# A change to a kernel

A Trainium2 kernel in Tile. Each change is traced through the code before it is run; then its result is given, and at the end why.

## The inputs

From the reference program:

~~~python
D_MODEL = 1024
BATCH = 1
SEQ = 1024
DEPTH = 1
DEC_BATCH = 8
DEC_SEQ = 1
PAST_LEN = 2048
PAGE_SIZE = 128
MIX_WIDTH = 2 * D_MODEL
SSD_WIDTH = MIX_WIDTH // 2
SSD_HEAD_DIM = 64
SSD_HEADS = SSD_WIDTH // SSD_HEAD_DIM
SSD_GROUPS = 4
SSD_HEADS_PER_GROUP = SSD_HEADS // SSD_GROUPS
SSD_STATE = 128
SSD_CHUNK = 128
CONV_W = 4
CONV_DIM = SSD_WIDTH + 2 * SSD_GROUPS * SSD_STATE
ATT_WIDTH = MIX_WIDTH // 4
ATT_HEAD_DIM = 64
ATT_HEADS = ATT_WIDTH // ATT_HEAD_DIM
DILATED_PAIRS = ((128, 1), (512, 4), (2048, 16))
MAX_WINDOW = 2048
ATT_BLOCK = 128
ROPE_THETA = 500000.0
ROPE_DIM = ATT_HEAD_DIM // 4
MEM_LEN = 256
CROSS_WIDTH = MIX_WIDTH // 4
CROSS_HEADS = 4
CROSS_HEAD_DIM = CROSS_WIDTH // CROSS_HEADS
NORM_EPS = 1e-6
N_IN = 2 * SSD_WIDTH + 2 * SSD_GROUPS * SSD_STATE + SSD_HEADS + 4 * ATT_WIDTH + 2 * CROSS_WIDTH
kernel_name = 'hymba_ssd_dilated_swa_memxattn_step'
F32 = jnp.float32
~~~

The reference program's inputs, by name, type and shape:

~~~text
x_prompt: float32 [1, 1024, 1024]
x_sample: float32 [8, 1, 1024]
mem_prompt: float32 [1, 256, 1024]
cache_win_k: float32 [1, 8, 2048, 8, 64]
cache_win_v: float32 [1, 8, 2048, 8, 64]
cache_mem_k: float32 [1, 8, 256, 4, 128]
cache_mem_v: float32 [1, 8, 256, 4, 128]
state_conv: float32 [1, 8, 3, 2048]
state_ssm: float32 [1, 8, 16, 64, 128]
pos_sample: int32 [8, 1]
ln_g: float32 [1, 1024]
w_in: float32 [1, 1024, 6160]
conv_w: float32 [1, 4, 2048]
conv_b: float32 [1, 2048]
dt_bias: float32 [1, 16]
a_log: float32 [1, 16]
d_skip: float32 [1, 16]
ssd_norm_g: float32 [1, 1024]
mem_norm_g: float32 [1, 1024]
w_mem_kv: float32 [1, 1024, 1024]
w_out: float32 [1, 2048, 1024]
final_norm_g: float32 [1024]
~~~

## The kernel

This version passes the check below. Parts that the changes do not touch are left out, as marked.

~~~python
import math
from collections import deque
from contextlib import ExitStack
import numpy as np
import concourse.bass as bass
import concourse.tile as tile
from concourse import mybir
from concourse._compat import with_exitstack
F32 = mybir.dt.float32
F32R = mybir.dt.float32r
I32 = mybir.dt.int32
AF = mybir.ActivationFunctionType
ALU = mybir.AluOpType
AX = mybir.AxisListType
PSUM = bass.MemoryType.PSUM
DRAM = bass.MemoryType.DRAM
P = 128
D = 1024
S = 1024
NB = 8
NT = S // P
KT = D // P
TOK = S + NB
CH = TOK // 3
EPS = 1e-6
BIG = 1.0e30
HUGE = 3.0e38
C_Z, C_X, C_B, C_C, C_DT = 0, 1024, 2048, 2560, 3072
C_Q, C_K, C_V, C_GA, C_QC, C_GC = 3088, 3600, 4112, 4624, 5136, 5648
@with_exitstack
def hybrid_step(ctx: ExitStack, tc: tile.TileContext, i, o):
    nc = tc.nc
    PE, ACT, DVE, POOL, SP = nc.tensor, nc.scalar, nc.vector, nc.gpsimd, nc.sync
    const = ctx.enter_context(tc.tile_pool(name="const", bufs=1))
    dram = ctx.enter_context(tc.tile_pool(name="dram", bufs=1, space=DRAM))
    phase = {}
    def psum_phase(name, **bufs):
        if phase:
            phase["guard"].__exit__(None, None, None)
        phase["guard"] = tc.tile_pool(name="psum" + name, bufs=1, space=PSUM, reuse_waits="tile")
        phase["pool"], phase["bufs"] = phase["guard"].__enter__(), bufs
    def bank(tag, name):
        return phase["pool"].tile([P, 512], F32, tag=tag, name=name, bufs=phase["bufs"][tag])
    psum_phase("A", acc=2, sc=2, tp=2, o=2)
    def load(name, shape, dt=F32, src=None, pool=const):
        t = pool.tile(shape, dt, tag=name, name=name)
        late(SP.dma_start(t, i[name] if src is None else src))
        return t
    hold = []
    def late(ins):
        if hold:
            after(hold[0], ins)
    def as32(ap):
        return ap.bitcast(F32)
    def split(h, l, src, hi=ACT, lo=POOL, mid=None):
        if hi is ACT:
            ACT.copy(h, src)
        else:
            hi.tensor_copy(h, src)
        lo.tensor_tensor(l, src, as32(h), op=ALU.subtract)
    ident = const.tile([P, P], F32, tag="ident", name="ident")
    identr = const.tile([P, P], F32R, tag="identr", name="identr")
    nhalf = const.tile([P, 1], F32, tag="nhalf", name="nhalf")
    POOL.memset(nhalf, -0.5)
    def rstd(out, ss, n, scale, eps):
        POOL.tensor_scalar(out, ss, scale, eps, op0=ALU.mult, op1=ALU.add)
        POOL.tensor_tensor(out, out, nhalf[:n], op=ALU.pow)
    guards = {}
    def open_pool(name, side="left"):
        guards[name] = tc.tile_pool(name=name, bufs=1, side=side, reuse_waits="tile")
        return guards[name].__enter__()
    def close_pool(*names):
        for name in names:
            guards.pop(name).__exit__(None, None, None)
# ... lines 75 to 77 left out
    def add(name, prepare, work, bar=False):
        fill.append([name, prepare, work, None, bar])
    def spend(ns):
        now[0] += ns
        for b in list(background):
            if now[0] >= b[0]:
                wait = next(b[1], None)
                if wait is None:
                    background.remove(b)
                else:
                    b[0] = now[0] + wait
    def ahead(most=2):
        for n, x in enumerate(list(fill)[:most]):
            if x[3] is None and not (n and fill[0][4] and fill[0][0] != "weights"):
                x[3] = (x[1](),)
    def step():
        while item or fill:
            if not item:
                ahead()
                x = fill.popleft()
                item.append((x[0], x[2](*x[3])))
            ns = next(item[0][1], None)
            if ns is not None:
                spend(ns)
                return ns
            finished.add(item.pop()[0])
        return 0
    def until(name):
        while name not in finished:
            if not step():
                assert name in finished, name
    def drain():
        while step():
            pass
    def drive(main, ratio):
        owed = 0.0
        for ns in main:
            owed += -ns if ns < 0 else ns * ratio
            if ns > 0:
                spend(ns)
            while owed > 0:
                ns = step()
                if not ns:
                    owed = 0.0
                owed -= ns
    def later(ns, work):
        background.append([now[0] + ns, work])
    def settle():
        while background:
            b = min(background)
            now[0] = max(now[0], b[0])
            spend(0)
    def product():
        return next(x for x in reversed(nc.cur_bb.bb.instructions) if x.engine == mybir.EngineType.PE)
    def after(product, ins):
        sync = mybir.DependencyInfo(mybir.DependencyClass.Sync, mybir.DependencyReason.DATA)
        tc.add_manual_dep(ins.ins, product.name, sync, reason="pace")
    small = ctx.enter_context(tc.tile_pool(name="small", bufs=1))
    sm_ = lambda shape, tag: small.tile(shape, F32, tag=tag, name=tag)
# ... lines 137 to 139 left out
    cat_d = dram.tile([2, NT, P, 8, P], F32, tag="cat_d", name="cat_d")
    z_d = dram.tile([8, P, S], F32, tag="z_d", name="z_d")
    w2_ = open_pool("w2", "right")
    hp_ = open_pool("hpool", "right")
    hTh = hp_.tile([P, KT, TOK], F32R, tag="hTh", name="hTh")
    hTl = hp_.tile([P, KT, TOK], F32R, tag="hTl", name="hTl")
# ... lines 146 to 149 left out
    def wpiece(name, src, n, start=None):
        if name in ("k3", "v2", "v3"):
            raw = xp_.tile([P, D], F32, tag="x", name="raw_" + name, bufs=2).rearrange("p (k n) -> p k n", k=2)
        elif name in ("q2", "q3"):
            raw = xp_.tile([P, 4, 512], F32, tag="mth" if name == "q2" else "mtl", name="raw_" + name)[:, :2]
        else:
            raw = wp_.tile([P, 2, 512], F32, tag="raw", name="raw_" + name, bufs=2)
# ... lines 157 to 160 left out
        h = wp_.tile([P, 2, 512], F32R, tag="wh", name="wh_" + name, bufs=5)
        l = wp_.tile([P, 2, 512], F32R, tag="wl", name="wl_" + name, bufs=5)
        split(h[:, :, :n], l[:, :, :n], raw[:, :, :n], lo=DVE)
        return h, l
    def wslot(name, cols, start=None, pieces=range(4)):
        out = []
        for j in pieces:
            off, src = 0, []
            for c0, n in cols:
                src.append((i["w_in"][256 * j:256 * j + 256, c0:c0 + n], off))
                off += n
            out.append(wpiece(f"{name}{j}", src, off, start))
        return out
    def tok_major(ps, slot, xh, xl, n=512, middle=None):
        for kt in range(KT):
            if kt == KT // 2 and middle:
                middle()
            wh, wl = (t[:, kt % 2, :n] for t in slot[kt // 2])
            PE.matmul(ps, lhsT=xh(kt), rhs=wh, start=(kt == 0), stop=False)
            PE.matmul(ps, lhsT=xh(kt), rhs=wl, start=False, stop=(kt == KT - 1 and not xl))
            if xl:
                PE.matmul(ps, lhsT=xl(kt), rhs=wh, start=False, stop=(kt == KT - 1))
            spend(640.0 if xl else 427.0)
    low = [DVE]
    def fslot(name, c0, n=P, w=None, start=None):
        raw = w2_.tile([P, KT, P], F32, tag="fraw", name="raw_" + name, bufs=2)[:, :, :n]
        load = SP.dma_start(raw, (i["w_in"] if w is None else w)[:, c0:c0 + n].rearrange("(k p) n -> p k n", p=P))
        if start:
            after(start, load)
        h = w2_.tile([P, KT, P], F32R, tag="fwh", name="wh_" + name, bufs=2)[:, :, :n]
        l = w2_.tile([P, KT, P], F32R, tag="fwl", name="wl_" + name, bufs=2)[:, :, :n]
        split(h, l, raw, lo=low[0])
        return h, l
    q_d = dram.tile([S, 512], F32, tag="q_d", name="q_d")
    def gain(name, pool):
        t = pool.tile([P, D], F32, tag="gain", name=name)
        SP.dma_start(t, i[name].unsqueeze(0).to_broadcast([P, D]))
        return t
    def norm_T(pool, name, src, n, g, dh, dl):
        x = pool.tile([P, D], F32, tag="x", name="x_" + name, bufs=2)[:n]
        SP.dma_start(x, src)
        sq = pool.tile([P, D], F32, tag="xsq", name="xsq_" + name)[:n]
        ss = pool.tile([P, 1], F32, tag="ss", name="ss_" + name, bufs=2)[:n]
        ACT.activation(sq, x, AF.Square, accum_out=ss)
        rs = pool.tile([P, 1], F32, tag="rs", name="rs_" + name, bufs=2)[:n]
# ... lines 206 to 216 left out
    def gain_of(name):
        def get():
            if name not in gains:
                gains[name] = gain(name, xp_)
            return gains[name]
        return get
    norms = {}
    def norm_start(T):
        if T in range(NT + 1):
            cs = slice(T * P, T * P + P) if T < NT else slice(S, TOK)
            src = i["x_prompt"][cs] if T < NT else i["x_sample"]
            high, low = (hTh[:, :, cs], hTl[:, :, cs]) if T < NT else (hTs[:, :, :NB], hTs[:, :, NB:])
            norms[T] = norm_T(xp_, f"{T}", src, cs.stop - cs.start, gain_of("ln_g"), high, low)
        elif T in ("m0", "m1"):
            ms = slice(int(T[1]) * P, int(T[1]) * P + P)
            norms[T] = norm_T(xp_, T, i["mem_prompt"][ms], P, gain_of("mem_norm_g"), mth[:, :, ms], mtl[:, :, ms])
        if T in norms:
            next(norms[T])
    def norm_end(T):
        for _ in norms.pop(T, ()):
            pass
    hTs = xc_.tile([P, KT, 2 * NB], F32R, tag="hTs", name="hTs")
# ... lines 239 to 246 left out
    def rope(out, x, n, c, s, eng):
        t = xp_.tile([P, 4, 8, 8], F32, tag="ropet", name="ropet")[:n]
        cb, sb = (v.unsqueeze(1).to_broadcast([n, 8, 8]) for v in (c, s))
        x1, x2 = x[:, :, 0:8], x[:, :, 8:16]
        eng.tensor_tensor(t[:, 0], x1, cb, op=ALU.mult)
        eng.tensor_tensor(t[:, 1], x2, sb, op=ALU.mult)
        eng.tensor_tensor(t[:, 2], x2, cb, op=ALU.mult)
        eng.tensor_tensor(t[:, 3], x1, sb, op=ALU.mult)
        eng.tensor_tensor(out[:, :, 0:8], t[:, 0], t[:, 1], op=ALU.subtract)
        eng.tensor_tensor(out[:, :, 8:16], t[:, 2], t[:, 3], op=ALU.add)
    def feature_tile(name, c0, done, m=P, lead=0):
        def work(wh, wl):
            for c in range(3):
                cs = slice(c * CH - (lead if c else 0), (c + 1) * CH)
                ps = bank("acc", f"{name}_{c}")[:m, :cs.stop - cs.start]
                for kt in range(KT):
                    PE.matmul(ps, lhsT=wh[:, kt], rhs=hTh[:, kt, cs], start=(kt == 0), stop=False)
                    PE.matmul(ps, lhsT=wl[:, kt], rhs=hTh[:, kt, cs], start=False, stop=False)
                    PE.matmul(ps, lhsT=wh[:, kt], rhs=hTl[:, kt, cs], start=False, stop=(kt == KT - 1))
                    if kt == KT - 1:
                        done(ps, c, cs)
                    yield 437.0
        add(name, lambda: fslot(name, c0, m), lambda slot: work(*slot))
    def gate(acc, key, kt, gs, name):
        def done(ps, c, cs):
            t = gp_.tile([P, CH], F32, tag="gt", name=f"gt_{name}{c}", bufs=2)
            g = gp_.tile([P, CH], F32, tag="gg", name=f"gg_{name}{c}", bufs=3)
# ... lines 274 to 284 left out
    def z_tile(f):
        zs_ = []
        def done(ps, c, cs):
            if c == 0:
                zs_.append(gp_.tile([P, S], F32, tag="z", name=f"z{f}"))
            z = zs_[0]
            t = gp_.tile([P, CH], F32, tag="gt", name=f"tz{f}{c}", bufs=2)
            ACT.activation(t, ps, AF.Tanh, scale=0.5)
            n = min(cs.stop, S) - cs.start
            DVE.scalar_tensor_tensor(z[:, cs.start:cs.start + n], t[:, :n], 1.0, ps[:, :n], op0=ALU.add, op1=ALU.mult)
            if n < CH:
                DVE.scalar_tensor_tensor(zs[:, f], t[:, n:], 1.0, ps[:, n:], op0=ALU.add, op1=ALU.mult)
                SP.dma_start(z_d[f], z)
        feature_tile(f"z{f}", C_Z + P * f, done)
    def sample_attention(b_, name, H, sets, q_rows, rows_k, rows_v, scale, new, out):
        hd, R = 512 // H, NB * H
        t_ = lambda shape, tag, bufs=1: b_.tile(shape, F32, tag=tag, name=tag + name, bufs=bufs)
        wide = lambda tag, bufs: b_.tile([P, 512], F32, tag=tag, name=tag + name, bufs=bufs)
# ... lines 303 to 313 left out
        W = sets * P + (NB if new else 0)
# ... lines 315 to 362 left out
        def load_v(n):
            if n < len(order):
                g, s_, c = order[n]
                tiles[n] = wide("kt", 5)
                SP.dma_start(tiles[n], rows_v(4 * g + c, s_))
# ... lines 368 to 397 left out
    CS = 128 ** -0.5
# ... lines 399 to 401 left out
    def sample_cross(b_):
        qc_d = dram.tile([NB, 512], F32, tag="qc_d", name="qc_d")
        tp = bank("tp", "qcT")
        for c in range(4):
            PE.transpose(tp[:NB, c * P:(c + 1) * P], qcs[:, c], ident)
        qcr = b_.tile([NB, 512], F32, tag="qcr", name="qcr")
        DVE.tensor_copy(qcr, tp[:NB])
        SP.dma_start(qc_d, qcr)
        mem = lambda a: lambda b, s_: a[b, s_ * P:(s_ + 1) * P]
        yield from sample_attention(b_, "m", 4, 2, qc_d, mem(ck), mem(cv), CS, None, oXs)
    def samples():
        yield from sample_attention(sa_, "w", 8, 3, qs_d, win(wk), win(wv), 0.125, (o["win_k_s"], o["win_v_s"], 3.0), oAs)
        while "qc3" not in finished:
            yield 1000.0
        yield from sample_cross(sa_)
    qs_d = dram.tile([NB, 512], F32, tag="qs_d", name="qs_d")
    mth = xp_.tile([P, KT, 256], F32R, tag="mth", name="mth")
    mtl = xp_.tile([P, KT, 256], F32R, tag="mtl", name="mtl")
    def join(out, ps, low):
        DVE.tensor_copy(out[:2 * NB], ps[:2 * NB])
        SP.dma_start(low, out[NB:2 * NB])
        DVE.tensor_tensor(out[:NB], out[:NB], low, op=ALU.add)
    def token_tile(name, T, out, row, middle=None):
# ... lines 425 to 427 left out
        t = xp_.tile([P, 512], F32, tag="qkv", name=f"{name}sb{T}", bufs=2)
# ... lines 429 to 431 left out
        else:
            tok_major(ps[:2 * NB], slot, lambda kt: hTs[:, kt], None)
            join(t, ps, xp_.tile([P, D], F32, tag="xsq", name=f"{name}low")[:NB, :512])
# ... lines 435 to 441 left out
    def memory_tile(f, slot):
        wh, wl = slot
        ps = bank("acc", f"mem{f}")[:, :256]
        for kt in range(KT):
            PE.matmul(ps, lhsT=wh[:, kt], rhs=mth[:, kt], start=(kt == 0), stop=False)
            PE.matmul(ps, lhsT=wl[:, kt], rhs=mth[:, kt], start=False, stop=False)
            PE.matmul(ps, lhsT=wh[:, kt], rhs=mtl[:, kt], start=False, stop=(kt == KT - 1))
        t = xp_.tile([P, 512], F32, tag="qkv", name=f"mkv{f}", bufs=2)[:, :256]
        DVE.tensor_copy(t, ps)
        SP.dma_start(o["mem_k" if f < 4 else "mem_v"][:, f % 4], t)
        spend(2600.0)
    def next_norm(T):
        def middle():
            norm_start(T + 2)
            norm_end(T + 1)
            if T + 1 == NT:
                for k, t in enumerate((hTh, hTl)):
                    POOL.tensor_copy(t[:, :, S:], hTs[:, :, k * NB:(k + 1) * NB])
        return middle
# ... lines 461 to 464 left out
    posf = xc_.tile([NB, 1], F32, tag="posf", name="posf")
    DVE.tensor_copy(posf, pos)
    ang = xc_.tile([NB, 8], F32, tag="ang", name="ang")
    DVE.tensor_scalar(ang, inv, posf, None, op0=ALU.mult)
    turn = xc_.tile([NB, 8], F32, tag="turn", name="turn")
    turni = xc_.tile([NB, 8], I32, tag="turni", name="turni")
# ... lines 471 to 473 left out
    red = xc_.tile([NB, 8], F32, tag="red", name="red")
# ... lines 475 to 479 left out
    for sign in (1.0, -1.0):
        over = xc_.tile([NB, 8], F32, tag=f"over{sign}", name="over")
# ... lines 482 to 484 left out
    sin_s = xc_.tile([NB, 8], F32, tag="sin_s", name="sin_s")
    cos_s = xc_.tile([NB, 8], F32, tag="cos_s", name="cos_s")
    halfpi = xc_.tile([NB, 1], F32, tag="halfpi", name="halfpi")
    POOL.memset(halfpi, math.pi / 2)
    ACT.activation(sin_s, red, AF.Sin)
    neg = xc_.tile([NB, 8], F32, tag="neg", name="neg")
# ... lines 491 to 501 left out
    selr = small.tile([P, 16], F32R, tag="selr", name="selr")
# ... lines 503 to 538 left out
    mkh = cp_.tile([P, 4, 256], F32R, tag="mkh", name="mkh")
    mkl = cp_.tile([P, 4, 256], F32R, tag="mkl", name="mkl")
    mvh = cp_.tile([P, 2, 4, P], F32R, tag="mvh", name="mvh")
    mvl = cp_.tile([P, 2, 4, P], F32R, tag="mvl", name="mvl")
    q_c, cacc = {}, {}
    def q_tile(c):
        def done(ps, n, cs):
            if n == 0:
                q_c[c] = [cp_.tile([P, S], F32R, tag=t, name=f"{t}{c}", bufs=3) for t in ("qch", "qcl")]
            qh, ql = q_c[c]
            e = min(cs.stop, S) - cs.start
            split(qh[:, cs.start:cs.start + e], ql[:, cs.start:cs.start + e], ps[:, :e], lo=DVE)
            if e < CH:
                DVE.tensor_copy(qcs[:, c], ps[:, e:])
        feature_tile(f"qc{c}", C_QC + P * c, done)
    def cross_attention():
        units = [(c, b, t) for c in range(4) for b in range(2) for t in range(2)]
        ps, pts, N = {}, {}, len(units)
        for n in range(N + 3):
            if n < N:
# ... lines 559 to 562 left out
                mx = cp_.tile([P, 3, 2], F32, tag="cmx", name=f"cmx{n}", bufs=4)
                p = ps[n] = cp_.tile([P, 2, 256], F32, tag="cp", name=f"cp{n}", bufs=3)
                for k in range(2):
                    T = 4 * b + 2 * t + k
# ... lines 567 to 578 left out
            if 2 <= n < N + 2:
# ... lines 580 to 584 left out
                pts[n - 2] = [cp_.tile([P, 2, 256], F32R, tag=x, name=f"{x}{n}", bufs=2) for x in ("cpth", "cptl")]
                split(*pts[n - 2], tp, lo=DVE)
                yield 436.0
            if n >= 3:
# ... lines 589 to 597 left out
                if t == 1:
                    if b == 0:
                        cacc[c] = ca_.tile([P, S], F32, tag="cacc", name=f"cacc{c}", bufs=4)
# ... lines 601 to 606 left out
    for f in range(8):
        t = cp_.tile([P, 256], F32, tag="mkr", name=f"mkr{f}", bufs=2)
# ... lines 609 to 634 left out
    selw, wts = ap_.tile([P, 8, P], F32R, tag="selw", name="selw"), ap_.tile([P, 3, P], F32R, tag="wts", name="wts")
    stage = ap_.tile([P, 8, P], F32, tag="att", name="selw_raw")
# ... lines 637 to 639 left out
    ml_d = dram.tile([4, 96, P], F32, tag="ml_d", name="ml_d")
    aacc = {}
    kl, halves = [], [slice(64 * h, 64 * h + 64) for h in range(2)]
    for h in range(2):
        kl.append(ap_.tile([P, S], F32R, tag=f"kl{h}", name=f"kl{h}"))
        POOL.memset(as32(kl[h][halves[1 - h]]), 0.0)
    raw_qk, qk = {}, {}
    def load_qk(hp, c):
        hs = slice(hp * P, (hp + 1) * P)
        raw_qk[hp, c] = [ap_.tile([P, 4, 2, 64], F32, tag=t, name=f"{t}_{hp}{c}", bufs=2) for t in ("qt", "kt")]
        for t, src in zip(raw_qk[hp, c], (q_d, o["win_k"])):
            SP.dma_start(t, src[512 * c:512 * c + 512, hs].rearrange("(c p) (h d) -> p c h d", p=P, h=2))
    def split_qk(hp, c):
        qt, kt = raw_qk.pop((hp, c))
        qs4 = ap_.tile([P, 4, 4, 64], F32R, tag="qs4", name=f"qs4_{hp}{c}")
        ks4 = ap_.tile([P, 4, 2, 2, 64], F32R, tag="ks4", name=f"ks4_{hp}{c}")
        kls = ap_.tile([P, 4, 2, 64], F32R, tag="kls", name=f"kls_{hp}{c}")
        ACT.copy(qs4[:, :, 0:4:3], qt)
        POOL.tensor_tensor(qs4[:, :, 1:3], qt, as32(qs4[:, :, 0:4:3]), op=ALU.subtract)
        ACT.copy(ks4.rearrange("p c h t d -> p (c h) t d"),
                 kt.rearrange("p c h d -> p (c h) d").unsqueeze(2).to_broadcast([P, 8, 2, 64]))
        POOL.tensor_tensor(kls, kt, as32(ks4[:, :, :, 0]), op=ALU.subtract)
        qk[hp, c] = qs4, ks4, kls
    def window_attention(hp):
        hs = slice(hp * P, (hp + 1) * P)
        big = lambda tag, dt=F32, bufs=1: ap_.tile([P, S], dt, tag=tag, name=f"{tag}_{hp}", bufs=bufs)
# ... lines 666 to 695 left out
        v1, v2, v3 = (ap_.tile([P, 8, P], F32, tag=f"v{n}", name=f"v{n}_{hp}") for n in range(3))
# ... lines 697 to 700 left out
        ml = ap_.tile([P, 2, 2, 3, 8], F32, tag="ml", name=f"ml_{hp}")
        acc = ap_.tile([P, 8, 3, P], F32, tag="acc", name=f"acc_{hp}")
# ... lines 703 to 715 left out
        def scores(n):
            nonlocal ob
            if n < N:
# ... lines 719 to 725 left out
                for h in range(2):
                    p = ps[n, h] = ap_.tile([P, 256], F32, tag="p", name=f"p_{hp}{n}{h}", bufs=7)
# ... lines 728 to 733 left out
        def transposed(n):
            nonlocal ob
            if 3 <= n < N + 3:
                k = len(units[n - 3][5])
                tp = bank("tp", f"pT_{hp}{n}").rearrange("p (h k) -> p h k", h=2)
                pt = pts[n - 3] = ap_.tile([P, 2, 256], F32, tag="pt", name=f"pt_{hp}{n}", bufs=3)
# ... lines 740 to 780 left out
    def merge(hp, ml, acc):
        tp = bank("tp", f"mlT_{hp}")
        PE.transpose(tp[:96, :P], ml.rearrange("p a h r u -> p (a h r u)"), ident)
        mlT = ap_.tile([96, P], F32, tag="mlT", name=f"mlT_{hp}", bufs=1)
        DVE.tensor_copy(mlT, tp[:96, :P])
        SP.dma_start(ml_d[hp], mlT)
        rb = ap_.tile([16, 2, 3, P], F32, tag="rb", name=f"rb_{hp}", bufs=1)
# ... lines 788 to 793 left out
        mm = ap_.tile([16, P], F32, tag="mm", name=f"mm_{hp}", bufs=1)
        wt = ap_.tile([16, 3, P], F32, tag="wt", name=f"wt_{hp}", bufs=1)
# ... lines 796 to 814 left out
        aacc[hp] = ap_.tile([P, S], F32, tag="att", name=f"att_{hp}")
# ... lines 816 to 827 left out
    def projections(names):
        for name in names.split():
            n = int(name[-1])
            if name[0] == "z":
                z_tile(n)
            else:
                feature_tile(name, C_GA + P * n, gate(aacc, f"att{n}", n, gsA[:, n], f"a{n}"))
# ... lines 835 to 852 left out
    one = lambda shape, tag, dt=F32: sc_.tile(shape, dt, tag=tag, name=tag)
    tmp = lambda shape, tag, dt=F32: dp_.tile(shape, dt, tag=tag, name=tag)
    dtT = zp_.tile([P, TOK], F32, tag="zt", name="dtT", bufs=3)[:32]
# ... lines 856 to 859 left out
    def dt_slot():
        raw = w2_.tile([P, KT, P], F32, tag="fraw", name="raw_dt", bufs=2)[:, :, :16]
        SP.dma_start(raw, i["w_in"][:, C_DT:C_DT + 16].rearrange("(k p) n -> p k n", p=P))
        w = w2_.tile([P, KT, P], F32R, tag="fwh", name="w_dt", bufs=2)[:, :, :32]
        split(w[:, :, :16], w[:, :, 16:], raw, lo=DVE)
        return w
    def dt_raw(w):
        for c in range(3):
            ps = bank("acc", f"dt_{c}")[:32, :CH]
            cs = slice(c * CH, (c + 1) * CH)
            for kt in range(KT):
                PE.matmul(ps, lhsT=w[:, kt], rhs=hTh[:, kt, cs], start=(kt == 0), stop=False)
                PE.matmul(ps, lhsT=w[:, kt], rhs=hTl[:, kt, cs], start=False, stop=(kt == KT - 1))
                yield 290.0
            ACT.copy(dtT[:, cs], ps)
        later(4000.0, dt_work())
# ... lines 876 to 923 left out
    ss_d = dram.tile([4, S], F32, tag="ss_d", name="ss_d")
    rs_d = dram.tile([4, S], F32, tag="rs_d", name="rs_d")
    def conv_tile(ft, pool, key):
        def silu(half):
            xc = xconv[key]
            t = cv_.tile([P, 512], F32, tag="tanh", name=f"th{ft}{half.start}")[:, :half.stop - half.start]
            ACT.activation(t, xc[:, half], AF.Tanh)
            DVE.scalar_tensor_tensor(xc[:, half], t, 1.0, xc[:, half], op0=ALU.add, op1=ALU.mult)
        def last():
            yield 2500.0
            silu(slice(2 * CH, S))
            ready.add(key)
        def done(ps, c, cs):
            if c == 0:
                xconv[key] = pool.tile([P, S], F32, tag=key[0], name=f"xc{ft}")
# ... lines 939 to 952 left out
        def place(ps, c, cs):
            if ft == 7 and c == 2:
                end.append(lambda: done(ps, c, cs))
            else:
                done(ps, c, cs)
            if ft == 7 and c == 0:
                early()
# ... lines 960 to 962 left out
    def conv_group(g):
        pool = (cvA_, cvB_)[g % 2]
        for key, ft in (("xB", 8 + g), ("x0", 2 * g), ("xC", 12 + g), ("x1", 2 * g + 1)):
            conv_tile(ft, pool, (key, g))
    def ssd_group(g):
# ... lines 968 to 970 left out
        for f in (2 * g, 2 * g + 1):
            zt[f] = zp_.tile([P, TOK], F32, tag="zt", name=f"zt{f}", bufs=3)[:, :S]
# ... lines 973 to 980 left out
        for k in range(13):
            ns = 0.0
            if k < 8:
# ... lines 984 to 988 left out
                xds[T] = sp_.tile([P, 4, 64], F32, tag="xdt", name=f"xdt{g}{T}", bufs=8)
                DVE.tensor_tensor(xds[T], x4, bc64(dt[:, T, hs]), op=ALU.mult)
                xes[T] = sp_.tile([P, 4, 64], F32, tag="xdd", name=f"xdd{g}{T}", bufs=3)
                DVE.tensor_tensor(xes[T], x4, bc64(dtd[:, T, hs]), op=ALU.mult)
                bts[T] = sp_.tile([P, P], F32, tag="bt", name=f"bt{g}{T}", bufs=3)
                DVE.tensor_copy(bts[T], tp[:, 256:384])
                ns += 327.0
            if k in (1, 5):
# ... lines 997 to 1001 left out
                cbms[b] = sp_.tile([P, 4, P], F32, tag="cbm", name=f"cbm{g}{b}", bufs=2)
                DVE.tensor_tensor(cbms[b], cbp.rearrange("p (t l) -> p t l", t=4), tri.unsqueeze(1).to_broadcast([P, 4, P]), op=ALU.mult)
                ns += 872.0
            if 2 <= k < 10:
                T = k - 2
                sn = bank("tp", f"sn{g}{T}")[:, :256]
                PE.matmul(sn, lhsT=bts.pop(T), rhs=xes.pop(T).rearrange("p h d -> p (h d)"), start=True, stop=True)
                new = sp_.tile([P, 4, 64], F32, tag="st", name=f"st{g}{T}", bufs=8)
# ... lines 1010 to 1012 left out
                else:
                    stc = sp_.tile([P, 4, 64], F32, tag="stc", name=f"stc{g}{T}")
# ... lines 1015 to 1018 left out
            if k >= 6 and k % 2 == 0:
# ... lines 1020 to 1024 left out
                for n in range(4):
                    T = 4 * b + n
# ... lines 1027 to 1031 left out
                yt = sp_.tile([P, 512], F32, tag="yt", name=f"yt{g}{u}")
# ... lines 1033 to 1037 left out
            if 2 <= k < 10:
# ... lines 1039 to 1042 left out
                m = ms[u] = sp_.tile([P, 4, P], F32, tag="m", name=f"m{g}{u}", bufs=4)
                for T in range(4):
                    ACT.activation(m[:, T], ab[:, cols(T)], AF.Relu, scale=-1.0, bias=acs[:, 4 * b + T, 4 * g + h:4 * g + h + 1])
                cx = cxs[u] = sp_.tile([P, 512], F32, tag="cx", name=f"cx{g}{u}", bufs=4)
# ... lines 1047 to 1054 left out
        so = sp_.tile([P, 256], F32, tag="so", name=f"so{g}", bufs=1)
# ... lines 1056 to 1058 left out
    def group_norm(g, zt):
        sr = zp_.tile([P, 256], F32, tag="sr", name=f"sr{g}", bufs=1)
        for b in range(2):
            sqs = [zp_.tile([P, 512], F32, tag="sq", name=f"sq{g}{b}{f}", bufs=2) for f in range(2)]
# ... lines 1063 to 1073 left out
        rs = zp_.tile([P, 8], F32, tag="rs", name=f"rs{g}", bufs=1)
# ... lines 1075 to 1080 left out
        for b in range(2):
            half = slice(512 * b, 512 * b + 512)
            rb = zp_.tile([P, 512], F32, tag="rsb", name=f"rsb{g}{b}", bufs=1)
# ... lines 1084 to 1097 left out
    raws, cts = {}, {}
    def out_raw(stage, half, q):
        r0 = 1024 * (1 - stage) + 256 * q
        name = f"oraw{stage}{half}{q}"
        if stage and (half or q > 1):
            raw = b_.tile([P, D], F32, tag="oraw", name=name, bufs=3)
        elif (stage, half, q) == (0, 0, 2):
            raw = w2_.tile([P, KT, P], F32, tag="fraw", name=name, bufs=2).rearrange("p k n -> p (k n)")
        else:
            raw = cv_.tile([P, D], F32, tag="oraw", name=name, bufs=2)
        raw = raw.rearrange("p (k n) -> p k n", k=2)
        SP.dma_start(raw, i["w_out"][r0:r0 + 256, 512 * half:512 * half + 512].rearrange("(k p) n -> p k n", p=P))
        return raw
    def out_piece(stage, half, q):
        name = f"{stage}{half}{q}"
        if (stage, half, q) in raws:
            raw = raws.pop((stage, half, q))
        else:
            raw = out_raw(stage, half, q)
        wh = out["ow"].tile([P, 2, 512], F32R, tag="owh", name="owh" + name, bufs=8)
        wl = out["ow"].tile([P, 2, 512], F32R, tag="owl", name="owl" + name, bufs=8)
        split(wh, wl, raw, lo=DVE)
        pieces[half, q] = wh, wl
    def x_raw(stage, T):
        ct = w2_.tile([P, 8, P], F32, tag="fraw", name=f"oct{stage}{T}", bufs=2)
        SP.dma_start(ct, cat_d[stage, T])
        return ct
    def x_split(stage, T, ct):
        xh, xl = (w2_.tile([P, 8, P], F32R, tag=t, name=f"o{t}{stage}{T}", bufs=2) for t in ("fwh", "fwl"))
        split(xh, xl, ct, lo=DVE)
        return xh, xl
    def early():
        ct = x_raw(0, 0)
        for q in range(3):
            raws[0, 0, q] = out_raw(0, 0, q)
        cts[0] = x_split(0, 0, ct)
    def out_chunk(stage, *Ts, fin=None):
        rows = lambda T: P if T < NT else NB
        def prepare():
            x = []
            for T in Ts:
                n = rows(T)
                if T == NT:
                    both = out["ow"].tile([P, 8, 2 * NB], F32R, tag="oxs", name=f"oxs{stage}")
                    xh, xl = both[:, :, :NB], both[:, :, NB:]
                    split(xh, xl, catSs if stage else catAXs, lo=DVE)
                elif T in cts:
                    xh, xl = cts.pop(T)
                else:
                    xh, xl = x_split(stage, T, x_raw(stage, T))
                xt = None
                if stage == 1:
                    xt = fin.tile([P, D], F32, tag="ox", name=f"ox{T}", bufs=2)[:n]
                    SP.dma_start(xt, i["x_prompt"][T * P:T * P + P] if T < NT else i["x_sample"])
                    POOL.tensor_tensor(yo[T][:n], yo[T][:n], xt, op=ALU.add)
                x.append((xh, xl, xt) if T < NT else (both, None, xt))
            return x
        def norm(T, sq):
            n, y = rows(T), yo[T][:rows(T)]
            if T == NT:
                sq = fin.tile([P, D], F32, tag="ox", name="olow", bufs=2)[:n]
                SP.dma_start(sq, yo[T][NB:2 * NB])
                DVE.tensor_tensor(y, y, sq, op=ALU.add)
            ss = fin.tile([P, 2], F32, tag="oss", name=f"oss{T}", bufs=2)[:n]
            for half in range(2):
                hs = slice(512 * half, 512 * half + 512)
                ACT.activation(sq[:, hs], y[:, hs], AF.Square, accum_out=ss[:, half:half + 1])
            POOL.tensor_tensor(ss[:, 0:1], ss[:, 0:1], ss[:, 1:2], op=ALU.add)
            rstd(ss[:, 0:1], ss[:, 0:1], n, 1.0 / D, EPS)
            dst = o["y"][T * P:T * P + n] if T < NT else o["y_s"]
            for cs in (slice(0, 512), slice(512, D)) if T == NT - 1 else (slice(0, D),):
                DVE.scalar_tensor_tensor(y[:, cs], y[:, cs], ss[:, 0:1], fg[:n, cs], op0=ALU.mult, op1=ALU.mult)
                SP.dma_start(dst[:, cs], y[:, cs])
        def work(xs):
            for half in range(2):
                ps = [bank("acc" if T < NT else "sc", f"op{stage}{T}{half}")[:rows(T) if T < NT else 2 * NB] for T in Ts]
                steps = [(kt, n) for kt in range(8) for n in range(len(Ts))]
                steps.sort(key=lambda x: -x[1] if half and Ts[0] else x[1])
                for at, (kt, n) in enumerate(steps):
                    T = Ts[n]
                    if half and at == 8:
                        ahead(1 + (T == NT))
                    wh, wl = (t[:, kt % 2] for t in pieces[half, kt // 2])
                    xh, xl, _ = xs[n]
                    parts = [(xh, wh), (xh, wl)] if T == NT else [(xh, wh), (xh, wl), (xl, wh)] if stage or Ts[0] else [(xh, wh), (xl, wh), (xh, wl)]
                    for j, (x, w) in enumerate(parts):
                        PE.matmul(ps[n], lhsT=x[:, kt], rhs=w, start=(kt == 0 and j == 0), stop=(kt == 7 and j == len(parts) - 1))
                    if kt == 7:
                        m = rows(T) if T < NT else 2 * NB
                        v = yo[T][:m, 512 * half:512 * half + 512]
                        if stage == 0:
                            ACT.copy(v, ps[n])
                        else:
                            DVE.tensor_tensor(v, v, ps[n], op=ALU.add)
                            if half:
                                norm(T, xs[n][2])
                    yield 640.0 if T < NT else 427.0
        add(f"out{stage}{Ts[-1]}", prepare, work, len(Ts) > 1)
    out = {}
    def open_out(_):
        close_pool("hpool")
        out["ow"] = open_pool("ow", "right")
        yo.extend(cvA_.tile([P, D], F32, tag=t, name=f"yo{T}") for T, t in enumerate(("xB", "x0", "xC", "x1")))
        out_chunk(0, 0, 1)
        for T in range(2, N1):
            out_chunk(0, T)
        out_piece(0, 0, 0)
        out_piece(0, 0, 1)
        end.pop()()
        out_piece(0, 0, 2)
        out_piece(0, 0, 3)
        ahead()
        for q in range(4):
            out_piece(0, 1, q)
        cvp = sc_.tile([P, 16, 3], F32, tag="cvp", name="cvp")
        POOL.tensor_copy(cvp, tails[:, :, :3])
        SP.dma_start(o["conv"], cvp)
        for _ in range(8):
            yield 500.0
    for g in range(3):
        conv_group(g + 1)
        if g == 2:
            add("open", lambda: None, open_out, True)
        until(f"conv{9 + g}")
        drive(ssd_group(g), (2.0, 2.0, 2.9)[g])
    xs_d = dram.tile([NB, 1024], F32, tag="xs_d", name="xs_d")
    bc_d = dram.tile([2, NB, 512], F32, tag="bc_d", name="bc_d")
    dt_d = dram.tile([NB, 16], F32, tag="dt_d", name="dt_d")
    def sample_conv():
        all_ = zp_.tile([P, TOK], F32, tag="zt", name="sconv", bufs=3)
        cut = lambda n, k: all_[:, n:n + 16 * NB * k]
        sv, new = (cut(n, 3).rearrange("p (f b k) -> p f b k", f=16, k=3) for n in (0, 384))
        u, t = (cut(n, 1).rearrange("p (f b) -> p f b", f=16) for n in (768, 896))
        SP.dma_start(dt_d, dts)
        SP.dma_start(sv, i["state_conv"])
        POOL.tensor_copy(new[:, :, :, 0:2], sv[:, :, :, 1:3])
        POOL.tensor_copy(new[:, :, :, 2], xsr)
        SP.dma_start(o["conv_s"], new)
        bc = lambda ap: ap.to_broadcast([P, 16, NB])
        DVE.tensor_tensor(u, xsr, bc(cw[:, :, 3:4]), op=ALU.mult)
        DVE.tensor_tensor(u, u, bc(cb.unsqueeze(2)), op=ALU.add)
        for k in range(3):
            DVE.tensor_tensor(t, sv[:, :, :, k], bc(cw[:, :, k:k + 1]), op=ALU.mult)
            DVE.tensor_tensor(u, u, t, op=ALU.add)
        ACT.activation(t, u, AF.Tanh)
        DVE.scalar_tensor_tensor(u, t, 1.0, u, op0=ALU.add, op1=ALU.mult)
        yield 38000.0
        for q in range(4):
            tp = bank("tp", f"xs{q}")
            for k in range(4):
                PE.transpose(tp[:NB, k * P:(k + 1) * P], u[:, 4 * q + k], ident)
            row = cv_.tile([P, 512], F32, tag="tanh", name=f"xrow{q}")[:NB]
            DVE.tensor_copy(row, tp[:NB])
            SP.dma_start(xs_d[:, 512 * q:512 * q + 512] if q < 2 else bc_d[q - 2], row)
            yield 1500.0
        finished.add("sample_conv")
    until("open")
    later(12000.0, sample_conv())
    drive(ssd_group(3), 1.5)
    close_pool("spool", "convB", "scpool")
    def sample_ssm(b_):
        t_ = lambda shape, tag, bufs=1: b_.tile(shape, F32, tag=tag, name=tag, bufs=bufs)
        x, dtc, na, dk = t_([P, 64], "sx"), t_([P, 1], "sdt"), t_([P, 1], "sna"), t_([P, 1], "sdk")
        bt, ct = t_([P, P], "sB"), t_([P, P], "sC")
        while "sample_conv" not in finished:
            yield 500.0
        SP.dma_start(x, xs_d.rearrange("b (h p) -> (b h) p", p=64))
        for t, src in ((bt, bc_d[0]), (ct, bc_d[1])):
            SP.dma_start(t, src.rearrange("b (g n) -> (b g) n", g=4).unsqueeze(1).to_broadcast([32, 4, P]))
        SP.dma_start(dtc, dt_d.rearrange("b (h o) -> (b h) o", o=1))
        SP.dma_start(na, i["a_log"].rearrange("(h o) -> h o", o=1).unsqueeze(0).to_broadcast([NB, 16, 1]))
        SP.dma_start(dk, i["d_skip"].rearrange("(h o) -> h o", o=1).unsqueeze(0).to_broadcast([NB, 16, 1]))
        ACT.activation(na, na, AF.Exp)
        DVE.tensor_tensor(na, na, dtc, op=ALU.mult)
        ACT.activation(na, na, AF.Exp, scale=-1.0)
        y_d = dram.tile([NB, 1024], F32, tag="y_d", name="y_d")
        xd, ys = t_([P, 64], "sxd"), t_([P, 64], "sys")
        DVE.tensor_scalar(xd, x, dtc, None, op0=ALU.mult)
        n8 = 8
        wide, hw, nq = [P, n8, P], {}, 64 // n8
        for k in range(nq + 2):
            while k == 4 and "out11" not in finished:
                yield 500.0
            if k < nq:
                hw[k] = h, w = t_(wide, "sh", 2), t_(wide, "sw", 2)
                r = slice(n8 * k, n8 * k + n8)
                after(product(), SP.dma_start(h, i["state_ssm"][:, r]))
                POOL.tensor_tensor(w, xd[:, r].unsqueeze(2).to_broadcast(wide), bt.unsqueeze(1).to_broadcast(wide), op=ALU.mult)
            if 1 <= k <= nq:
                h, w = hw[k - 1]
                DVE.scalar_tensor_tensor(h, h, na, w, op0=ALU.mult, op1=ALU.add)
                SP.dma_start(o["ssm_s"][:, n8 * (k - 1):n8 * k], h)
                POOL.tensor_tensor(w, h, ct.unsqueeze(1).to_broadcast(wide), op=ALU.mult)
            if k >= 2:
                DVE.tensor_reduce(ys[:, n8 * (k - 2):n8 * (k - 1)], hw.pop(k - 2)[1], axis=AX.X, op=ALU.add)
            yield 5000.0 if k > 3 else 2500.0
        DVE.scalar_tensor_tensor(ys, x, dk, ys, op0=ALU.mult, op1=ALU.add)
        SP.dma_start(y_d.rearrange("b (h p) -> (b h) p", p=64), ys)
        yr = t_([NB, 1024], "yr")
        SP.dma_start(yr, y_d)
        yield 3000.0
        tp = bank("tp", "ysT")
        for k in range(8):
            PE.transpose(tp[:, NB * k:NB * k + NB], yr[:, k * P:(k + 1) * P], ident[:NB, :NB])
        yz, sq = t_([P, 8, NB], "yz"), t_([P, 8, NB], "ysq")
        DVE.tensor_tensor(yz, tp[:, :64].rearrange("p (f b) -> p f b", b=NB), zs, op=ALU.mult)
        DVE.tensor_tensor(sq, yz, yz, op=ALU.mult)
        yield 2000.0
        ps = bank("tp", "yss")
        PE.matmul(ps[:, :64], lhsT=ones, rhs=sq.rearrange("p f b -> p (f b)"), start=True, stop=True)
        rs, ss = t_([P, 4, NB], "yrs"), t_([P, 8, NB], "yss")
        DVE.tensor_copy(ss, ps[:, :64].rearrange("p (f b) -> p f b", b=NB))
        ssv = ss.rearrange("p (g f) b -> p g f b", f=2)
        DVE.tensor_tensor(rs, ssv[:, :, 0], ssv[:, :, 1], op=ALU.add)
        POOL.tensor_scalar(rs, rs, 1.0 / 256, 4 * EPS, op0=ALU.mult, op1=ALU.add)
        POOL.tensor_tensor(rs, rs, nhalf.unsqueeze(2).to_broadcast([P, 4, NB]), op=ALU.pow)
        yzv = yz.rearrange("p (g f) b -> p g f b", f=2)
        DVE.tensor_tensor(yzv, yzv, rs.unsqueeze(2).to_broadcast([P, 4, 2, NB]), op=ALU.mult)
        DVE.tensor_tensor(catSs, yz, ng.unsqueeze(2).to_broadcast([P, 8, NB]), op=ALU.mult)
    op2 = open_pool("op2")
    fg = gain("final_norm_g", op2)
    yo += [op2.tile([P, D], F32, tag=f"yo{T}", name=f"yo{T}") for T in range(N1, NT + 1)]
    b_ = open_pool("bpool")
    for q in range(4):
        raws[1, 0, q] = out_raw(1, 0, q)
    raws[1, 1, 0] = out_raw(1, 1, 0)
    later(0, sample_ssm(b_))
    for Ts in ((4,), (5,), (6,), (NT, 7)):
        out_chunk(0, *Ts)
    def next_weights(_):
        for half in range(2):
            for q in range(4):
                out_piece(1, half, q)
        yield from ()
    add("weights", lambda: None, next_weights, True)
    for Ts in ((0, 1), (2,), (3,), (4,), (5,), (6,), (NT,), (7,)):
        out_chunk(1, *Ts, fin=op2)
    until("out16")
    settle()
    drain()
    close_pool("bpool", "op2", "conv", "convA", "zpool", "ow", "w2")
    phase["guard"].__exit__(None, None, None)
IN_SHAPES = ["x_prompt", "x_sample", "mem_prompt", "cache_win_k", "cache_win_v", "cache_mem_k", "cache_mem_v",
             "state_conv", "state_ssm", "pos_sample", "ln_g", "w_in", "conv_w", "conv_b", "dt_bias", "a_log",
             "d_skip", "ssd_norm_g", "mem_norm_g", "w_mem_kv", "w_out", "final_norm_g"]
OUTS = {
    "y": (S, D), "y_s": (NB, D), "win_k": (S, 512), "win_v": (S, 512), "mem_k": (P, 4, 256), "mem_v": (P, 4, 256),
    "conv": (P, 16, 3), "ssm": (1024, 128), "win_k_s": (NB, 512), "win_v_s": (NB, 512),
    "conv_s": (P, 16, NB, 3), "ssm_s": (P, 64, 128),
}
def feature_tiles(a):
    a = a.reshape(a.shape[:-1] + (a.shape[-1] // P, P))
    return np.ascontiguousarray(np.moveaxis(a, (-1, -2), (0, 1)))
def arrays_in(inp):
    a = {n: np.asarray(inp[n]) for n in IN_SHAPES}
    out = {
        "x_prompt": a["x_prompt"][0], "x_sample": a["x_sample"][:, 0], "mem_prompt": a["mem_prompt"][0],
        "cache_win_k": a["cache_win_k"].reshape(NB, 2048, 512), "cache_win_v": a["cache_win_v"].reshape(NB, 2048, 512),
        "cache_mem_k": a["cache_mem_k"].reshape(NB, 256, 512), "cache_mem_v": a["cache_mem_v"].reshape(NB, 256, 512),
        "state_conv": feature_tiles(a["state_conv"][0]), "state_ssm": a["state_ssm"].reshape(P, 64, 128),
        "pos_sample": a["pos_sample"], "ln_g": a["ln_g"][0], "w_in": a["w_in"][0],
        "conv_w": feature_tiles(a["conv_w"][0]), "conv_b": feature_tiles(a["conv_b"][0]),
        "dt_bias": a["dt_bias"][0], "a_log": a["a_log"][0], "d_skip": a["d_skip"][0],
        "ssd_norm_g": feature_tiles(a["ssd_norm_g"][0]), "mem_norm_g": a["mem_norm_g"][0],
        "w_mem_kv": a["w_mem_kv"][0], "w_out": a["w_out"][0], "final_norm_g": a["final_norm_g"],
    }
    out["dt_bias_p"], out["a_log_p"] = (np.tile(a[n][0], (P, 1)) for n in ("dt_bias", "a_log"))
    out["d_skip_p"] = np.repeat(a["d_skip"][0].reshape(8, 2).T, 64, axis=0)
    inv = (500000.0 ** (-np.arange(8) / 8.0)).astype(np.float32)
    ang = (np.arange(S, dtype=np.float32)[:, None] * inv).astype(np.float64)
    lay = lambda t: np.ascontiguousarray(t.astype(np.float32).reshape(NT, P, 8).transpose(1, 0, 2))
    out["cos"], out["sin"], out["inv"] = lay(np.cos(ang)), lay(np.sin(ang)), inv
    out["ident"] = np.eye(P, dtype=np.float32)
    off = np.arange(P)[:, None] + P - np.arange(256)[None]
    out["mask1"] = np.where((off >= 0) & (off <= P), 0.0, -BIG).astype(np.float32)
    row = np.arange(P)[:, None, None]
    to = np.arange(8)[None, :, None] + 8 * (np.arange(P)[None, None] // 64)
    out["selw"] = 0.5 * ((row == to) | (row == to + 32)).astype(np.float32)
    off = np.arange(P)[:, None] - np.arange(P)[None]
    out["mask3"] = np.where((off >= 0) & (off % 2 == 0), 0.0, -BIG).astype(np.float32)
    row = np.arange(P) % 32
    for H in (8, 4):
        out[f"hmask{H}"] = (row[:, None] == np.arange(512)[None] // (512 // H)).astype(np.float32)
    out["selb"] = (np.arange(P)[:, None] // 32 == np.arange(4)[None]).astype(np.float32)
    out["eyen"] = np.where(np.eye(NB) > 0, 0.0, -BIG).astype(np.float32)
    out["tri"] = np.triu(np.ones((P, P), np.float32))
    out["sel"] = np.concatenate([np.eye(16), np.eye(16), np.zeros((96, 16))]).astype(np.float32)
    return {n: np.ascontiguousarray(v) for n, v in out.items()}
def kernel(**inputs):
    import concourse.bacc as bacc
    from concourse.bass_utils import run_bass_kernel_spmd
    nc = bacc.Bacc("TRN2", target_bir_lowering=False, num_devices=1)
    arrays = arrays_in(inputs)
    i = {n: nc.dram_tensor(n, a.shape, mybir.dt.from_np(a.dtype), kind="ExternalInput").ap() for n, a in arrays.items()}
    o = {n: nc.dram_tensor("o_" + n, s, F32, kind="ExternalOutput").ap() for n, s in OUTS.items()}
    with tile.TileContext(nc, schedule_with_timeline_sim=True) as tc:
        hybrid_step(tc, i, o)
    r = run_bass_kernel_spmd(nc, [arrays], core_ids=[0]).results[0]
    r = {n: np.asarray(r["o_" + n]) for n in OUTS}
    conv = r["conv"].transpose(2, 1, 0).reshape(1, 1, 3, 2048)
    conv_s = r["conv_s"].transpose(2, 3, 1, 0).reshape(1, NB, 3, 2048)
    mem = lambda a: np.ascontiguousarray(a.transpose(2, 1, 0)).reshape(1, 1, 256, 4, 128)
    return (
        r["y"].reshape(1, S, D), r["y_s"].reshape(NB, 1, D),
        r["win_k"].reshape(1, 1, S, 8, 64), r["win_v"].reshape(1, 1, S, 8, 64),
        mem(r["mem_k"]), mem(r["mem_v"]),
        np.ascontiguousarray(conv), r["ssm"].reshape(1, 1, 16, 64, 128),
        r["win_k_s"].reshape(1, NB, 1, 8, 64), r["win_v_s"].reshape(1, NB, 1, 8, 64),
        np.ascontiguousarray(conv_s), r["ssm_s"].reshape(1, NB, 16, 64, 128),
    )
~~~

## The check

Each version is built for the chip and then run in the instruction-level simulator with its race detector on. The run must end, and the outputs must be finite and agree with the reference within bounds. A version can fail by a data race, a semaphore race, a deadlock, NaN or inf, wrong values, a read of memory that it has not written, or a refusal by the build. The simulator fills memory that was never written with NaN and refuses most reads of bytes that still belong to an earlier tile. Tile gives a tile its slot at its first write; tiles of one tag take their slots in the order in which the code first writes them, while other ready work may be reordered; a deadlock over slots is found when the kernel is built.

## Change 1, to the kernel above

~~~diff
--- before.py
+++ after.py
@@ -1295,7 +1295,7 @@
         SP.dma_start(y_d.rearrange("b (h p) -> (b h) p", p=64), ys)
         yr = t_([NB, 1024], "yr")
         SP.dma_start(yr, y_d)
-        yield 3000.0
+        yield 6500.0
         tp = bank("tp", "ysT")
         for k in range(8):
             PE.transpose(tp[:, NB * k:NB * k + NB], yr[:, k * P:(k + 1) * P], ident[:NB, :NB])
~~~

### Trace

1. There is one hunk. In `sample_ssm`, after `SP.dma_start(yr, y_d)`, `yield 3000.0` becomes `yield 6500.0`. No tile, tag, shape, index, bank or operand changes. What moves is the emission point of the `ysT` transposes, the `yz`/`sq` work, the `yss` matmul and the final write of `catSs`, relative to the output-projection items.

2. The consumer of `catSs` is the stage-1 NT chunk's `prepare`: `split(xh, xl, catSs if stage else catAXs, lo=DVE)`. Dependencies follow emission order, so a read emitted before the last line of `sample_ssm` would not wait for it. Is the write still emitted first?

3. When does that `prepare` run? The stage-1 items are out11, out12, out13, out14, out15, out16, out18, out17. `ahead()` prepares the first two entries each time an item starts. At the start of out15 these are out15 and out16. At the start of out16 they are out16 and out18; out16's bar flag is `len(Ts) > 1`, False, so out18 is not held back. The extra `ahead(1 + (T == NT))` needs `at == 8`, and single chunks have `at` 0 to 7 only. The deadline is therefore the start of out16, not `until("out16")` and not `settle()`.

4. Where does the generator begin its final run? At `k == 4` it waits on `"out11" not in finished`, polling with 500. Each spend in out11 is 640, so it is polled on every one. `step` adds out11 to `finished`, starts out12, takes its first 640 and calls `spend`. Call that spend s=1; k=4 is emitted inside it.

5. Is k=4 certainly reached by then? From registration, stage 0 still holds three chunks of 16 × 640 = 10240 each, then (NT,7) with 16 × 427 + 16 × 640 = 17072, then out11 with 32 × 640 = 20480: 68272 in all. `sample_conv` nominally needs 12000 + 38000 + 4 × 1500 = 56000, counted from before `ssd_group(3)`, and k=0..3 need four waits of 2500, about 10240. That sum is about 66000 even if `ssd_group(3)` is given no time. Its body is partly left out, but printed lines add at least 8 × 327 + 2 × 872 = 4360 to its `ns`, and fill items driven beside it spend more. The generator is waiting at k=4 in time.

6. Trips by hand: 5000 takes 8 spends (5120). k=4 at s=1, k=5 at 9, k=6 at 17, k=7 at 25, k=8 at 33, k=9 at 41. The loop ends at s=49, where `ys`, `y_d` and the `yr` load are emitted.

7. Before the change, 3000 took 5 spends: `ysT` at s=54, then 2000 took 4 spends, so `catSs` at s=58. Now 6500 takes 11 spends (10 give only 6400): `ysT` at s=60. Then 2000 takes 4 (2560): the last part, ending in `DVE.tensor_tensor(catSs, yz, ...)`, is at s=64.

8. How many spends precede the start of out16? out12 to out15 are four chunks, each 2 halves × 8 kt = 16 yields of 640, so 64 spends, s=1 to 64. Is s=64 before the deadline or after it? The last yield of out15 is returned by `next`, `spend(ns)` runs the background and emits `catSs`, and `step` returns. Only the next `step` sees out15 exhausted and calls `ahead()`. The write comes first, with no spend to spare. The comparison is `now[0] >= b[0]`, with 560 of slack at s=64 and 540 at s=60, so rounding does not decide it. `next_weights` yields nothing and lies before out11.

9. Could the later `tp` banks or PE order make a cycle? `ysT` and `yss` use tag `tp`, while out12 to out15 use `acc`. `yss` waits for `sq` on DVE, whose inputs are `ysT`, itself waiting for the `yr` DMA, all emitted earlier. Out18's split on ACT and DVE is emitted after its producer. None of these waits points to later work, and slots of `b_` tags keep their own order.

10. Does `y_d` to `yr` rely on the delay? No: the DMA read of a written DRAM tile is a tracked dependency, and `yr` is a tracked tile for the transposes. A longer delay only relaxes it. `bpool` closes after `settle()` and `drain()`, when the generator has ended.

11. Forecast: the riskiest access is out18's read of `catSs`. It closes on `spend(ns)` preceding the next `ahead()`: write at spend 64, read after spend 64. The margin is one step, but the order is fixed by arithmetic. The version should pass.

Verdict before the run: it passes the check (chance of passing: 93 in 100).

### Result

The version passed the check.

## Why change 1 passed

A near version read memory that it had not written, or went out of bounds:

~~~text
RuntimeError: Attempt to read data for sbuf tensor catSs_76 (id: 13) accessed memory that's uninitialized
~~~

From that version to this one:

~~~diff
--- before.py
+++ after.py
@@ -1296,5 +1296,5 @@
         yr = t_([NB, 1024], "yr")
         SP.dma_start(yr, y_d)
-        yield 10000.0
+        yield 6500.0
         tp = bank("tp", "ysT")
         for k in range(8):
~~~

The rule comes from the code and is matched by the message: a read is ordered only behind a write already emitted, so `catSs` must be written before the sample chunk's `prepare` runs `split(xh, xl, catSs if stage else catAXs, lo=DVE)`. `ahead()` prepares two entries, so this happens when out16 starts and out18 is next.

Between out11 finishing and that point lie out12 to out15: 4 × 16 = 64 spends of 640. `sample_ssm` leaves its k = 4 hold on spend 1, and six trips of 5000 take 8 spends each, reaching the `yr` load at spend 49. `yield 6500.0` takes 11 spends (60). `yield 2000.0` takes 4 (64). `step` calls `spend(ns)` before it returns, so `DVE.tensor_tensor(catSs, yz, ...)` is emitted on the last spend before `ahead()` runs.

The near version's `yield 10000.0` takes 16 spends, putting the `ysT` transposes at 65 and `catSs` at 69. Its split is therefore emitted before any write of `catSs`, has no producer to wait for, and reads memory that is uninitialized, which is what the message reports for `catSs_76`. The differing line is that delay alone.

On a chip. No chip run of this version is shown, and a pass in the simulator leaves that open.

The trace in hindsight. The forecast was right. Steps 3, 7 and 8 decided it: the deadline at the start of out16, the write at spend 64, and `spend(ns)` coming before the next `ahead()`. Recounted: 64 spends from out12 to out15, loop end at 49, 60 and 64 after the change, 54 and 58 before it, slack 540 and 560, and 68272 for the spends up to the end of out11. Step 5 leans partly on `ssd_group`, whose body is partly left out, and totals the waits of `sample_conv` without rounding them up to whole spends; the pass is consistent with k = 4 being reached in time. The result settles the doubts about a late `catSs` write and a slot deadlock for this build.

To carry over. When a delay in a background generator changes, count spends to its last write and compare with the moment the reader is prepared, including look-ahead such as `ahead()`, rather than when the reading item runs.
